# A change to a kernel

A Trainium2 kernel in raw Bass. Each change is traced through the code before it is run; then its result is given, and at the end why.

## The inputs

From the reference program:

~~~python
D_MODEL = 2048
BATCH = 1
SEQ = 256
DEPTH = 1
CHUNK = 64
D_MIX = D_MODEL
NORM_EPS = 1e-6
DSA_WIDTH = D_MIX // 2
DSA_HEAD_DIM = 128
DSA_HEADS = DSA_WIDTH // DSA_HEAD_DIM
IDX_HEADS = 16
IDX_DIM = 64
TOPK_MAX = 256
ROPE_THETA = 10000.0
RWKV_WIDTH = D_MIX - DSA_WIDTH
RWKV_HEAD_DIM = 64
RWKV_HEADS = RWKV_WIDTH // RWKV_HEAD_DIM
DECAY_LORA = 64
AICL_LORA = 64
GATE_LORA = 160
GN_EPS = 64e-5
N_GROUPS = 4
EXPERTS_PER_GROUP = 4
N_EXPERTS = N_GROUPS * EXPERTS_PER_GROUP
TOP_K_IN_GROUP = 2
D_EXPERT = 512
DSA_SPLITS = (DSA_WIDTH, DSA_WIDTH, DSA_WIDTH, IDX_HEADS * IDX_DIM, IDX_DIM, IDX_HEADS)
RWKV_SPLITS = (RWKV_WIDTH, DECAY_LORA, RWKV_WIDTH, RWKV_WIDTH, AICL_LORA, GATE_LORA)
DSA_COLS = sum(DSA_SPLITS)
RWKV_COLS = sum(RWKV_SPLITS)
IN_COLS = DSA_COLS + RWKV_COLS
DEPTH_2 = 2
HEAD_DIM = 128
EPS = 1e-6
DN_QK_HEADS = 8
DN_V_HEADS = 16
DN_DK = 128
DN_DV = 128
DN_CONV = 4
DN_CHUNK = 64
SW_HEADS = 8
SW_PATTERNS = ((128, 1), (512, 4), (2048, 16))
def setup_inputs(seed=0):
    out = dict(first_inputs(seed))
    for name, value in second_inputs(seed + 1).items():
        if name != "x":
            out[name + "_2"] = value
    return out
def setup_inputs(seed=0):
    import zlib
    import numpy as np
    out = dict(_drawn_inputs(seed))
    spreads = {}
    factors = {'q_gain': 4.986,
     'k_gain': 6.255,
     'k_k': 21.787,
     'ln_x_w': 12.994,
     'ln_x_b': 27.634,
     'b_route_group': 8.0,
     'b_route_expert': 23.059,
     'g_ffn': 4.313,
     'dn_norm_w_2': 23.272,
     'norm_w_2': 2.985}
    for name, (base, spread) in spreads.items():
        noise = np.random.default_rng([zlib.crc32(name.encode()), seed]).standard_normal(out[name].shape)
        drawn = base * np.exp(spread * noise) if base else spread * noise
        out[name] = __import__('jax').numpy.asarray(drawn.astype(out[name].dtype))
    for name, factor in factors.items():
        out[name] = (out[name] * factor).astype(out[name].dtype)
    return out
~~~

## The kernel

This version passes the check below. Parts that the changes do not touch are left out, as marked.

~~~python
import numpy as np
import concourse.bass as bass
from concourse import mybir
from concourse.alu_op_type import AluOpType as ALU
from contextlib import ExitStack
F32 = mybir.dt.float32
F32R = mybir.dt.float32r
ACT = mybir.ActivationFunctionType
AX = mybir.AxisListType.X
P = 128
S = 256
D = 2048
# ... lines 13 to 18 left out
DSA_H, IDX_H, RWKV_P, DN_H, SW_H = 8, 16, 8, 8, 8
# ... lines 20 to 28 left out
U_WOUT = U_T1 + 6 * RWKV_P - 6
# ... lines 30 to 48 left out
T1_AT = _consumed(2 * U_T1, [("F", 0), ("F", 1), ("W", 0), ("F", 2), ("F", 3), ("W", 1), ("F", 4), ("W", 2)] +
                  [("F", n) for n in range(5, 12)] + [("W", 3)], RWKV_P, 12, 0, 4)
# ... lines 51 to 61 left out
def _moe_halves():
# ... lines 63 to 69 left out
    return large[:alone] + [v for _, _, v in mixed] + others
# ... lines 71 to 97 left out
def program(nc, stream, x_in, vecs_in, c0_in, c1_in, c2_in, lora_in, route_in, rbias_in, out):
    ctx = ExitStack()
    with ctx:
# ... lines 101 to 112 left out
        h_hi, h_lo = h_both[:, 0, :, :], h_both[:, 1, :, :]
        y_both = sb("y_both", [P, 2, 24, S], F32R)
        y_hi, y_lo = y_both[:, 0, :, :], y_both[:, 1, :, :]
# ... lines 116 to 124 left out
        gp = ctx.enter_context(nc.psum_tensor("gp", [P, 3, 512], F32))
        pm = ctx.enter_context(nc.psum_tensor("pm", [P, 5, 512], F32))
# ... lines 127 to 156 left out
        s_evac = [sem(f"s_evac{k}") for k in range(3)]
# ... lines 158 to 164 left out
        EV_T1 = plus(EV_RW0, 2, 2, 2)
        EV_AB = plus(EV_T1, 6 * RWKV_P - 6, 4 * RWKV_P, 0)
# ... lines 167 to 198 left out
        (kraw, misc, dwda, dg1, mixd, qraw, t_1, t_2, krope, qrope, relu, isc, wtok, top8), _ = areas(
            L1, [(S,), (S + 1,), (S + 1,), (S + 1,), (S,), (2, S), (S,), (S,), (S,), (2, S), (2, 3 * P), (3 * P,), (NT, 16),
                 (NT, 8)])
        (r_raw, d_raw, r_S, r_lora), _ = areas(ARENA - 2051, [(3, S + 1), (3, S), (P,), (3 * P,)])
# ... lines 203 to 210 left out
        (r_C, r_al0), _ = areas(lw0, [(4, P), (4, P)])
        r_N = r_al0
        (r_gates,), _ = areas(lw0, [(2 * S,)])
# ... lines 214 to 226 left out
        (hf, n_rs, n_xg), _ = areas(0, [(KT, S), (S,), (12, S)])
        (rl, w16, w16b, m8, m8b, oneh, key, kmax, iota48, t4, ee, prod, ohord, prodr, rank, g1v, g4, e4, gs, pg, gr,
         prode, es, w16e, w16eb, m8e, m8be, w4, wd, ws, iota, htok, sel, sg, hef), _ = areas(
# ... lines 230 to 235 left out
        RT_PE = {"logits": 1, "logits_T": 2, "rows0": 3, "count": 4, "rank": 5, "rows1": 6, "rows2": 7, "rows3": 8, "rows4": 9,
# ... lines 237 to 240 left out
        s_rt_pe, s_rt_dv, s_rt_ac = sem("s_rt_pe"), sem("s_rt_dv"), sem("s_rt_ac")
        diag = hef.rearrange("p (t e c) -> p t e c", t=NT, e=4)
        (bce, y_st, t_st, u_st), _ = areas(0, [(EPG, S), (4 * DEXP,), (DEXP,), (DEXP,)])
# ... lines 244 to 269 left out
        (n_o,), _ = areas(n_end - 8 - 6 * P, [(4, P)])
        n_vn = n_gs.rearrange("p v (c t) -> p (v c) t", c=NT)
        assert n_end <= ARENA - 3084
        (n_raw, n_z, w_raw, w_v0, w_z), _ = areas(ARENA - 3084, [(4, S + 3), (2, S), (4, S), (S,), (S,)])
        n_at = L2 + 4 * S
        (n_al0,), _ = areas(n_at, [(4, P)])
        n_N, n_C = n_al0, n_E1
        n_yf = n_E2[:, :, :].rearrange("p (h c) t -> p h (c t)", h=2)
        (_, w_t2, w_qk, w_v, w_l0, w_l1, w_p0, w_p1, w_pT, w_nm, w_sum, w_yf, w_sg), w_end = areas(
            L2, [(4, S), (4, S), (4, S), (NT, P), (3 * P,), (3 * S,), (P,), (S,), (3, P), (NT,), (NT,), (S,), (S,)])
        assert w_end <= ARENA - 3084
        (q_b, q_c, q_cu, q_z, q_a), _ = areas(0, [(3, S), (3, S), (3, S + 2), (3, S), (3, S)])
# ... lines 282 to 290 left out
        def _(sp):
# ... lines 292 to 347 left out
        def _(pool):
# ... lines 349 to 375 left out
            for p in range(RWKV_P):
                rwkv(p, p == RWKV_P - 1)
# ... lines 378 to 384 left out
            def added(j, i):
                if (i, "F", 2 * j + 1) not in T2_AT:
                    return
                bank = 2 if j == 10 else 0
                pool.wait_ge(s_evac[bank], EV_T2[2] + i + 1 if bank else EV_T2[0] + 11 * i + min(j + 1, 11))
                G.tensor_tensor(fed(j), head[:, 0:S], head[:, S:2 * S], ALU.add).then_inc(sem("s_fed"), 1)
            def turn2(i, last=False):
# ... lines 392 to 400 left out
                pool.wait_ge(sem("s_fed"), 12 * i + 4)
                pool.wait_ge(s_inv, 9 * (i + RWKV_P) + 9)
                swapped(w_t2, w_raw, 16)
                for j in range(6, 12):
                    added(j, i)
            for i in range(DN_H):
                turn2(i, i == DN_H - 1)
            sum_blocks(3, SUMMED[3], ACC[3])
            pool.wait_ge(s_evac[0], EV_SC[0])
            pool.wait_ge(s_evac[1], EV_SC[1])
            pool.wait_ge(sem("s_hlo"), 4 * 4)
            G.memset(q_cu[:, :, 0:2], 0.0).then_inc(s_zero, 1)
            sum_blocks(4, SUMMED[4], ACC[4])
        def cut_parts(v, kind):
            if kind == "D":
                return [v.rearrange("p (t b c) -> p b t c", b=2, c=P)[:, b, :, :] for b in range(2)]
            return [v[:, b * SUB * P // 2:(b + 1) * SUB * P // 2] for b in range(2)]
        @block.tensor
        def _(pe):
            T = nc.tensor
            def half(out_ap, sub, i, step, hi, lo, kts, first, last, tiles=(0, SUB)):
                slot = sub % RING
                if tiles[0] == 0:
                    pe.wait_ge(s_lo, sub + 1 + step * i)
                for t in range(*tiles):
                    w = slice(t * P, (t + 1) * P)
                    o, k = out_ap[t] if isinstance(out_ap, list) else out_ap, kts[t]
                    T.matmul(o, w_hi[:, slot, w], hi[:, k, :], start=first[t], stop=False)
                    T.matmul(o, w_hi[:, slot, w], lo[:, k, :], start=False, stop=False)
                    ins = T.matmul(o, w_lo[:, slot, w], hi[:, k, :], start=False, stop=last[t])
                if tiles[1] == SUB:
                    ins.then_inc(s_sub, 1)
            def wide_half(bank, sub, i, step, both, kts, first, last, tiles=(0, SUB)):
                slot = sub % RING
                if tiles[0] == 0:
                    pe.wait_ge(s_lo, sub + 1 + step * i)
                for t in range(*tiles):
                    w = slice(t * P, (t + 1) * P)
                    T.matmul(bank.rearrange("p (a b) -> p a b", a=2), w_hi[:, slot, w], both[:, :, kts[t], :], start=first[t],
                             stop=False)
                    ins = T.matmul(bank[:, 0:S], w_lo[:, slot, w], both[:, 0, kts[t], :], start=False, stop=last[t])
                if tiles[1] == SUB:
                    ins.then_inc(s_sub, 1)
            def wide_unit(k, u, i, step, both):
                for hf_ in range(2):
                    wide_half(gp[:, k, :], 2 * u + hf_, i, 2 * step, both, [SUB * hf_ + t for t in range(SUB)],
                              [hf_ == 0 and t == 0 for t in range(SUB)], [hf_ == 1 and t == SUB - 1 for t in range(SUB)])
            def cut_half(o, n, kts, first, last):
                sub = 2 * U_MOE + n
                pe.wait_ge(sem("s_cut_lo"), CUT.index(n) + 1)
                if n < 2:
                    pe.wait_ge(sem("s_hlo"), 4 + 2 * n + 1)
                for t in range(SUB):
                    w = slice(t * P, (t + 1) * P)
                    if t == SUB // 2:
                        pe.wait_ge(s_lo, sub + 1)
                        if n < 2:
                            pe.wait_ge(sem("s_hlo"), 4 + 2 * n + 2)
                    T.matmul(o, w_hi[:, sub % RING, w], h_hi[:, kts[t], :], start=first and t == 0, stop=False)
                    T.matmul(o, w_hi[:, sub % RING, w], h_lo[:, kts[t], :], start=False, stop=False)
                    ins = T.matmul(o, w_lo[:, sub % RING, w], h_hi[:, kts[t], :], start=False, stop=last and t == SUB - 1)
                ins.then_inc(s_sub, 1)
            def unit(k, u, i, step, hi, lo):
                for hf_ in range(2):
                    half(gp[:, k, 0:S], 2 * u + hf_, i, 2 * step, hi, lo, [SUB * hf_ + t for t in range(SUB)],
                         [hf_ == 0 and t == 0 for t in range(SUB)], [hf_ == 1 and t == SUB - 1 for t in range(SUB)])
            def feed(n, i, u0, per, ev, tiles=(0, SUB)):
                j = n // 2
                k, first = j % 3, n % 2 == 0
                if first and tiles[0] == 0:
                    pe.wait_ge(s_evac[k], ev[k] + per // 3 * i + j // 3)
                half(gp[:, k, 0:S], 2 * u0 + n, i, 2 * per, h_hi, h_lo, [SUB * (n % 2) + t for t in range(SUB)],
                     [first and t == 0 for t in range(SUB)], [not first and t == SUB - 1 for t in range(SUB)], tiles)
            def norm_sum(n):
                pe.wait_ge(sem("s_acc"), ACC[n + 1])
                T.matmul(pm[:, 4, 0:S], ones[:, :], n_rs, start=True, stop=False)
                for at, (k, merges) in enumerate(PE_SUMS[n]):
                    if merges:
                        pe.wait_ge(sem("s_merged"), merges)
                    else:
# ... lines 481 to 486 stand in the diff
                    T.matmul(pm[:, 3, 0:S], w_hi[:, sub % RING, 0:P], w_hi[:, sub % RING, 0:S], start=True, stop=True)
            def first_unit(k, u, n):
                busy_until_norm(2 * u)
                for q in range(4):
                    hf_, cut = q // 2, q % 2 * SUB // 2
                    pe.wait_ge(sem("s_hlo"), 4 * n + q + 1)
                    half(gp[:, k, 0:S], 2 * u + hf_, 0, 0, h_hi, h_lo, [SUB * hf_ + t for t in range(SUB)],
                         [hf_ == 0 and t == 0 for t in range(SUB)], [hf_ == 1 and t == SUB - 1 for t in range(SUB)],
                         (cut, cut + SUB // 2))
            def transposes(pairs, s):
                for o, i_ in pairs:
                    ins = T.transpose(o, i_, ident)
                ins.then_inc(s, 1)
            def inverse(first, state, N, C, C0, it, fill, mid=None, after=None):
                top = slice(0, 64)
                C6 = C[top].rearrange("p a b -> p (a b)")
                for lv in range(7):
                    pe.wait_ge(s_inv, 9 * it + lv + 1)
                    for s_ in range(4):
                        if lv < 6:
                            ins = T.transpose(pm[:, 0, s_ * P:(s_ + 1) * P], (state if lv else first)[:, s_, :], ident)
                        else:
                            ins = T.transpose(pm[top, 0, s_ * 64:(s_ + 1) * 64], state[top, s_, 0:64], ident[top, 0:64])
                    ins.then_inc(s_trn, 1)
                    fill(2 * lv)
                    if lv == 6 and mid is not None:
                        mid()
                    pe.wait_ge(s_trno, 7 * it + lv + 1)
                    if lv < 6:
                        pe.wait_ge(s_blk, 6 * it + lv + 1)
                    for s_ in range(4):
                        if lv < 6:
                            ins = T.matmul(pm[:, 1, s_ * P:(s_ + 1) * P], (C if lv else C0)[:, s_, :], N[:, s_, :], start=True,
                                           stop=True)
                        else:
                            ins = T.matmul(pm[top, 1, s_ * 64:(s_ + 1) * 64], C6[:, s_ * 64:(s_ + 1) * 64], state[top, s_, 64:P],
                                           start=True, stop=True)
                    ins.then_inc(s_prod, 1)
                    fill(2 * lv + 1)
                    if after is not None:
                        after(lv)
            LAST_FOLD = (None, (gp[:, 0, :], pm[:, 2, :]), (gp[:, 1, :], gp[:, 2, :]), (gp[:, 0, :], pm[:, 2, :]))
            EIGHTH1 = {at: q for q, at in enumerate([0, 1, 2, 4, 5, 6, 7, 8, 9, 10, 11, 12])}
            EIGHTH2 = {at: q for q, at in enumerate([0, 2, 3, 4, 5, 6, 7, 8, 9, 10, 11, 12])}
            pe.wait_ge(s_zero, 1)
            norm_sum(0)
            for j in range(4):
                if j == 0:
                    first_unit(0, U_PRO, 0)
                else:
                    if j >= 3:
                        pe.wait_ge(s_evac[j % 3], EV_PRO[j % 3] + j // 3)
                    unit(j % 3, U_PRO + j, 0, 0, h_hi, h_lo)
                if j == 0:
                    pe.wait_ge(s_load, 16 * LOADS)
                    pe.wait_ge(s_evac[0], 1)
                    T.matmul(pm[:, 0, 0:S], con("perm_i"), kraw, start=True, stop=True).then_inc(sem("s_ix_rot"), 1)
                if j == 1:
                    pe.wait_ge(s_evac[1], 1)
                    transposes([(pm[:, 4, c * P:(c + 1) * P], misc[:, 1 + c * P:1 + (c + 1) * P]) for c in range(NT)],
                               sem("s_once_T"))
            def rotation(b):
                pe.wait_ge(s_evac[(4 + b) % 3], (4 + b) // 3 + 1)
                pe.wait_ge(sem("s_ix_rope"), 1 + b)
                T.matmul(pm[:, 0, 0:S], con("perm_i"), qraw[:, b % 2, :], start=True, stop=True).then_inc(sem("s_ix_rot"), 1)
            def scores(b):
                pe.wait_ge(sem("s_ix_rope"), 2 + b)
                if b:
                    pe.wait_ge(sem("s_ix_relu"), 2 * b)
                for qt in range(NT):
                    for hd in range(2):
                        rows = slice(64 * hd, 64 * hd + 64)
                        ins = T.matmul(pm[:, 2 + hd, SEEN[qt]], qrope[rows, b % 2, qt * P:(qt + 1) * P],
                                       krope[rows, 0:(qt + 1) * P], start=True, stop=True)
                        if qt == NT - 1:
                            ins.then_inc(sem("s_ix_sc"), 1)
            for b in range(IDX_H // 2 + 6):
                u = 4 + b
                pe.wait_ge(s_evac[u % 3], u // 3)
                for hf_ in range(2):
                    half(gp[:, u % 3, 0:S], 2 * (U_PRO + u) + hf_, 0, 0, h_hi, h_lo, [SUB * hf_ + t for t in range(SUB)],
                         [hf_ == 0 and t == 0 for t in range(SUB)], [hf_ == 1 and t == SUB - 1 for t in range(SUB)])
                    if 1 <= b <= IDX_H // 2:
                        (rotation, scores)[hf_](b - 1)
            def feed1(n, i, last, tiles=(0, SUB)):
                if last:
                    return
                first = n % 2 == 0
                if first and tiles[0] == 0:
                    pe.wait_ge(s_evac[0], EV_T1[0] + 6 * i + n // 2)
                half(gp[:, 0, 0:S], T1_AT[i, "F", n], 0, 0, h_hi, h_lo, [SUB * (n % 2) + t for t in range(SUB)],
                     [first and t == 0 for t in range(SUB)], [not first and t == SUB - 1 for t in range(SUB)], tiles)
            def fold1(i, w, banks, tiles=(0, SUB)):
                half([banks[t // 4][:, t // 2 % 2 * S:(t // 2 % 2 + 1) * S] for t in range(SUB)], T1_AT[i, "W", w], 0, 0, y_hi, y_lo,
                     [(i - 1, DSA_H + i - 1)[t % 2] for t in range(SUB)], [t % 2 == 0 for t in range(SUB)],
                     [t % 2 == 1 for t in range(SUB)], tiles)
            def fold1_piece(i, q):
                w, cut = 1 + q // 4, q % 4 * 2
                if cut == 0 and w == 1:
                    pe.wait_ge(s_evac[0], EV_T1[0] + 6 * i)
                elif cut == 0:
                    pe.wait_ge(s_evac[1], EV_T1[1] + 4 * (i - 1) + w - 1)
                if cut == 4 and w == 1:
                    pe.wait_ge(sem("s_rw_R"), 2 * i + 2)
                fold1(i, w, LAST_FOLD[w], (cut, cut + 2))
            def fold1_turn(i, w):
                if i and (i < RWKV_P - 1 or w == 0):
                    pe.wait_ge(s_evac[1], EV_T1[1] + 4 * (i - 1) + w)
                    pe.wait_ge(s_evac[2], EV_T1[2])
                    fold1(i, w, (gp[:, 1, :], gp[:, 2, :]))
            def feed1_eighth(at, i, last):
                if at in EIGHTH1:
                    q = EIGHTH1[at]
                    if last:
                        fold1_piece(i, q)
                    feed1(5 + q // 4, i, last, (q % 4 * 2, q % 4 * 2 + 2))
            def dsa(lv, i):
                if lv == 1:
                    pe.wait_ge(sem("s_rw_tok"), i + 1)
                    transposes([(pm[:, 4, c * P:(c + 1) * P], d_raw[:, 2, c * P:(c + 1) * P]) for c in range(NT)],
                               sem("s_at_vT"))
                if lv == 2:
                    pe.wait_ge(sem("s_at_v"), i + 1)
                    pe.wait_ge(sem("s_at_qk"), i + 1)
                    for qt in range(NT):
                        ins = T.matmul(pm[:, 4, SEEN[qt]], d_qk[:, 0, qt * P:(qt + 1) * P], d_qk[:, 1, 0:(qt + 1) * P],
                                       start=True, stop=True)
                    ins.then_inc(sem("s_ds_sc"), 1)
                if lv == 6:
                    pe.wait_ge(sem("s_at_pTo"), i + 1)
                    T.matmul(pm[:, 4, 0:P], d_v[:, 0, :], d_pT[:, 0, :], start=True, stop=True)
                    T.matmul(pm[:, 4, P:S], d_v[:, 0, :], d_pT[:, 1, :], start=True, stop=False)
                    T.matmul(pm[:, 4, P:S], d_v[:, 1, :], d_pT[:, 2, :], start=False, stop=True).then_inc(sem("s_at_o"), 1)
            def dsa_turned(i):
                pe.wait_ge(sem("s_at_pr"), i + 1)
                transposes([(pm[:, 3, k * P:(k + 1) * P], d_pr[:, k * P:(k + 1) * P]) for k in range(3)], sem("s_at_pT"))
            def rwkv(p, last=False):
                pe.wait_ge(sem("s_rw_lw"), 16 * p + 16)
                T.matmul(pm[:, 0, 0:S], r_lora[0:64, 0:P], tanh_a[0:64, :], start=True, stop=True)
                T.matmul(pm[:, 1, 0:S], r_lora[64:P, 0:P], tanh_a[64:P, :], start=True, stop=True)
                T.matmul(pm[:, 2, 0:S], r_lora[:, P:2 * P], sig1, start=True, stop=False)
                T.matmul(pm[:, 2, 0:S], r_lora[0:32, 2 * P:3 * P], sig2[0:32, :], start=False,
                         stop=True).then_inc(sem("s_lora_in"), 1)
                feed1(0, p, last)
                feed1(1, p, last)
# ... lines 632 to 639 stand in the diff
                if last:
                    fold1_turn(p, 0)
                feed1(3, p, last)
                fold1_turn(p, 1)
                feed1(4, p, last)
                pe.wait_ge(sem("s_rw_ops"), p + 1)
                transposes([(pm[:, 3, 0:P], r_mix[:, 2, 0:P]), (pm[:, 3, P:2 * P], r_mix[:, 2, P:S]),
                            (pm[:, 3, 2 * P:3 * P], r_bt[:, 0:P]), (pm[:, 3, 3 * P:4 * P], r_kt[:, 0:P])], sem("s_rw_tT"))
                pe.wait_ge(sem("s_rw_g"), p + 1)
                for c in range(NT):
                    cols = slice(c * P, (c + 1) * P)
                    for hd in range(2):
                        rows = slice(64 * hd, 64 * hd + 64)
                        T.matmul(pm[:, hd, c * P:(c + 1) * P], r_bt[rows, cols], r_at[rows, cols], start=True, stop=True)
                    for hd in range(2):
                        rows = slice(64 * hd, 64 * hd + 64)
                        ins = T.matmul(pm[:, hd, (2 + c) * P:(3 + c) * P], r_kt[rows, cols], r_at[rows, cols], start=True,
                                       stop=True)
                        if c == NT - 1:
                            ins.then_inc(sem("s_rw_mA"), 1)
                pe.wait_ge(sem("s_qk_rv"), p + 1)
                for c in range(NT):
                    cols = slice(c * P, (c + 1) * P)
                    for hd in range(2):
                        rows = slice(64 * hd, 64 * hd + 64)
                        T.matmul(pm[:, (2, 4)[hd], c * P:(c + 1) * P], r_bt[rows, cols], r_rt[rows, cols], start=True, stop=True)
                    for hd in range(2):
                        rows = slice(64 * hd, 64 * hd + 64)
                        ins = T.matmul(pm[:, (2, 4)[hd], (2 + c) * P:(3 + c) * P], r_kt[rows, cols], r_rt[rows, cols], start=True,
                                       stop=True)
                        if c == NT - 1:
                            ins.then_inc(sem("s_rw_mR"), 1)
                fold1_turn(p, 2)
                pe.wait_ge(sem("s_rw_R"), 2 * p + 1)
                def fill(at):
                    feed1_eighth(at, p, last)
                    if at == 2:
                        pe.wait_ge(sem("s_rw_R"), 2 * p + 2)
                inverse(r_Y, r_Y, r_N, r_C, r_C, p, fill, lambda: dsa_turned(p), lambda lv: dsa(lv, p))
                pe.wait_ge(s_inv, 9 * p + 9)
                for c in range(NT):
                    if c:
                        pe.wait_ge(sem("s_rw_S"), p + 1)
                    for hd in range(2):
                        o = slice(c * P + 64 * hd, c * P + 64 * hd + 64)
                        if c:
                            T.matmul(pm[:, 3, o], r_at[:, P:S], r_S[:, 64 * hd:64 * hd + 64], start=True, stop=False)
                        ins = T.matmul(pm[:, 3, o], r_Aak[:, 2 * hd + c, :], r_tok[:, c, 64 * hd:64 * hd + 64],
                                       start=c == 0, stop=True)
                    ins.then_inc(sem("s_rw_mrhs"), 1)
                    if c == 0:
                        pe.wait_ge(s_y, Y_T1 + 2 * p + 1)
                        feed1(8, p, last)
                    pe.wait_ge(sem("s_rw_rhs"), NT * p + c + 1)
                    for hd in range(2):
                        o = slice(c * P + 64 * hd, c * P + 64 * hd + 64)
                        ins = T.matmul(pm[:, 4, o], r_Y[:, 2 * hd + c, :], r_rhs[:, c, 64 * hd:64 * hd + 64], start=True,
                                       stop=True)
                    ins.then_inc(sem("s_rw_mU"), 1)
                    feed1(9 + c, p, last)
                    pe.wait_ge(sem("s_rw_U"), NT * p + c + 1)
                    if c == 0:
                        T.matmul(pm[:, 0, 0:P], r_tok[:, 2, :], r_U[:, 0, :], start=True, stop=False)
                        T.matmul(pm[:, 0, 0:P], r_tok[:, 3, :], r_tok[:, 0, :], start=False,
                                 stop=True).then_inc(sem("s_rw_mS"), 1)
                    for hd in range(2):
                        o = slice(c * P + 64 * hd, c * P + 64 * hd + 64)
                        v = slice(64 * hd, 64 * hd + 64)
                        if c:
                            T.matmul(pm[:, 1, o], r_rt[:, P:S], r_S[:, v], start=True, stop=False)
                        T.matmul(pm[:, 1, o], r_R[:, hd, c, :], r_U[:, c, v], start=c == 0, stop=False)
                        ins = T.matmul(pm[:, 1, o], r_R[:, hd, 2 + c, :], r_tok[:, c, v], start=False, stop=True)
                ins.then_inc(sem("s_rw_my"), 1)
                pe.wait_ge(sem("s_rw_yt"), p + 1)
                if last:
                    pe.wait_ge(s_evac[1], EV_T1[1] + 4 * (p - 1) + 4)
                transposes([(pm[:, 2, c * P:(c + 1) * P], r_X[:, c, :]) for c in range(NT)], sem("s_rw_yT"))
                feed1(11, p, last)
                pe.wait_ge(sem("s_rw_yTo"), p + 1)
                T.matmul(pm[:, 3, 0:S], con("heads"), r_X[:, 2:4, :].rearrange("p a b -> p (a b)"), start=True, stop=True)
                T.matmul(pm[:, 3, S:2 * S], con("heads"), r_D[:, 2, :], start=True, stop=True).then_inc(sem("s_rw_mean"), 1)
                fold1_turn(p, 3)
                pe.wait_ge(sem("s_rw_yc2"), p + 1)
                T.matmul(pm[:, 4, 0:S], con("heads"), r_Y[:, 2:4, :].rearrange("p a b -> p (a b)"), start=True,
                         stop=True).then_inc(sem("s_rw_var"), 1)
            pe.wait_ge(sem("s_lora_in"), 4)
            for p in range(RWKV_P):
                rwkv(p, p == RWKV_P - 1)
            def logits(q):
                pe.wait_ge(s_evac[1], EV_T1[1] + 4 * (RWKV_P - 1) + max(q + 1, 2))
# ... lines 730 to 735 stand in the diff
                    pe.wait_ge(sem("s_rt_in"), 1)
                    logits(0)
                pe.wait_ge(s_evac[1], EV_T1[1] + 4 * (RWKV_P - 1) + (w if w == 3 else 0))
                fold1(RWKV_P, w, ((gp[:, 1, :], gp[:, 2, :]), (pm[:, 0, :], pm[:, 1, :]), (pm[:, 2, :], pm[:, 3, :]),
                                  (gp[:, 1, :], gp[:, 2, :]))[w])
            logits(1)
            logits(2)
            norm_sum(1)
            logits(3).then_inc(s_rt_pe, 1)
            htok_bank = [gp[:, 0, :], gp[:, 1, :], gp[:, 2, :], pm[:, 4, :], pm[:, 0, :], pm[:, 3, :], pm[:, 0, :], pm[:, 3, :]]
            def token_rows(b):
                pe.wait_ge(sem("s_hf"), 4 + b % 4 + 1)
                if b >= 6:
                    pe.wait_ge(s_rt_ac, RT_AC[f"rows{b - 2}"])
# ... lines 750 to 760 stand in the diff
            T.matmul(pm[:, 2, 64:68], con("incl"), oneh[:, 0, :], start=True, stop=True)
# ... lines 762 to 768 stand in the diff
                    return
                half(o, sub, 0, 0, h_hi, h_lo, [SUB * hf_ + t for t in range(SUB)],
                     [hf_ == 0 and t == 0 for t in range(SUB)], [hf_ == 1 and t == SUB - 1 for t in range(SUB)])
            def down(sub, e, k, o):
                hed_hi, hed_lo = [v.rearrange("p (b c) -> p b c", b=4) for v in he_halves[e]]
                cut = sub - 2 * U_MOE in CUT
                if cut:
                    pe.wait_ge(sem("s_cut_lo"), CUT.index(sub - 2 * U_MOE) + 1)
                else:
                    pe.wait_ge(s_lo, sub + 1)
                if k >= 2:
                    pe.wait_ge(sem("s_me_dn"), k - 1)
                for b in range(2):
                    ob = o[:, b * S:(b + 1) * S]
                    if cut and b:
                        pe.wait_ge(s_lo, sub + 1)
                    for t in range(4):
                        w = slice((2 * t + b) * P, (2 * t + b + 1) * P)
                        T.matmul(ob, w_hi[:, sub % RING, w], hed_hi[:, t, :], start=t == 0, stop=False)
                        T.matmul(ob, w_hi[:, sub % RING, w], hed_lo[:, t, :], start=False, stop=False)
                        ins = T.matmul(ob, w_lo[:, sub % RING, w], hed_hi[:, t, :], start=False, stop=t == 3)
                ins.then_inc(s_sub, 1)
            def packed(sub, hf_, out_ap, src_hi, src_lo, k0, first, last):
                pe.wait_ge(s_lo, sub + 1)
                for r in range(2):
                    k = k0 + 2 * hf_ + r
                    w = slice(4 * r * P, 4 * (r + 1) * P)
                    T.matmul(out_ap, src_hi[:, k, :], w_hi[:, sub % RING, w], start=k == first, stop=False)
                    T.matmul(out_ap, src_hi[:, k, :], w_lo[:, sub % RING, w], start=False, stop=False)
                    ins = T.matmul(out_ap, src_lo[:, k, :], w_hi[:, sub % RING, w], start=False, stop=k == last)
                ins.then_inc(s_sub, 1)
            def stacked(sub, hf_, out_ap, both, k0, first, last):
                pe.wait_ge(s_lo, sub + 1)
                for r in range(2):
                    k = k0 + 2 * hf_ + r
                    w = slice(4 * r * P, 4 * (r + 1) * P)
                    if k == first:
                        T.matmul(out_ap, both[:, k, :], w_hi[:, sub % RING, w], start=True, stop=False)
                    ins = T.matmul(out_ap[0:64], both[:, k, 0:64], w_lo[:, sub % RING, w], start=False, stop=False)
                    if k != first:
                        ins = T.matmul(out_ap, both[:, k, :], w_hi[:, sub % RING, w], start=False, stop=k == last)
                ins.then_inc(s_sub, 1)
            def weights_by_slot():
                pe.wait_ge(s_rt_dv, RT_DV["diag"])
                pe.wait_ge(s_rt_ac, RT_AC["rows7"])
                for tt in range(NT):
                    T.matmul((pm[:, 0, :], pm[:, 2, :])[tt], ones[:, :], diag[:, tt, :, :].rearrange("p e c -> p (e c)"),
                             start=True, stop=True).then_inc(s_rt_pe, 1)
                for j in range(3):
                    for tt in range(NT):
                        ins = T.matmul(pm[:, 3, S + 4 * j:S + 4 * j + 4], sel[:, tt, j, :], w4[:, tt, :], start=tt == 0,
                                       stop=tt == NT - 1)
                for j in range(3):
                    bank = pm[:, 1, j * S:(j + 1) * S] if j < 2 else pm[:, 3, 0:S]
                    for tt in range(NT):
                        ins = T.transpose(bank[:, tt * P:(tt + 1) * P], sel[:, tt, j, :], ident)
                ins.then_inc(s_rt_pe, 1)
            def gather_two(part):
                pe.wait_ge(s_rt_ac, RT_AC["slots"])
                if part:
                    pe.wait_ge(sem("s_gat"), 4)
                for b in range(4):
                    for q in range(2):
                        kt = 8 * part + 2 * b + q
                        for tt in range(NT):
                            ins = T.matmul(pm[:, b, q * S:(q + 1) * S], htok[:, tt, kt, :],
                                           sel[:, tt, 0:2, :].rearrange("p j c -> p (j c)"), start=tt == 0, stop=tt == NT - 1)
                    ins.then_inc(sem("s_gt"), 1)
            def gather_third(r):
                if r == 0:
                    pe.wait_ge(sem("s_me_up"), DENSE)
                else:
                    pe.wait_ge(sem("s_gat"), 8 + r)
                for q in range(4):
                    for tt in range(NT):
                        ins = T.matmul(pm[:, 4, q * P:(q + 1) * P], htok[:, tt, 4 * r + q, :], sel[:, tt, 2, :], start=tt == 0,
                                       stop=tt == NT - 1)
                ins.then_inc(sem("s_gt"), 1)
            def scatter(j, kts, bank):
                for q, kt in enumerate(kts):
                    o, w = bank[:, q * S:(q + 1) * S], slice(kt * P, (kt + 1) * P)
# ... lines 850 to 867 left out
            def turned_small(e):
# ... lines 869 to 871 left out
                bank = pm[:, 3, :] if e < 2 * EPG - 1 else gp[:, 1, :]
                for k in range(4):
                    ins = T.transpose(bank[:, k * P:k * P + 64], u_st[0:64, k * P:(k + 1) * P], ident[0:64, 0:64])
# ... lines 875 to 979 left out
            for j in range(6):
                pe.wait_ge(s_evac[j % 3], EV_DN0[j % 3] + j // 3)
                unit(j % 3, U_DN0 + j, 0, 0, h_hi, h_lo)
# ... lines 983 to 985 left out
            def feed2(n, i, tiles=(0, SUB)):
# ... lines 987 to 989 left out
                bank = 2 if j == 10 else 0
                if first and tiles[0] == 0:
                    if bank:
# ... lines 993 to 996 left out
                wide_half(gp[:, bank, :], T2_AT[i, "F", n], 0, 0, h_both, [SUB * (n % 2) + t for t in range(SUB)],
                     [first and t == 0 for t in range(SUB)], [not first and t == SUB - 1 for t in range(SUB)], tiles)
            def fold2(i, w, bank, tiles=(0, SUB)):
                at = [SUB * w + t for t in range(SUB)]
                half([bank(a // 6)[:, a // 3 % 2 * S:(a // 3 % 2 + 1) * S] for a in at], T2_AT[i, "W", w], 0, 0, y_hi, y_lo,
# ... lines 1002 to 1018 left out
            def delta(i):
# ... lines 1020 to 1052 left out
                inverse(n_A, n_Y, n_N, n_C, n_A, i + RWKV_P, fill)
                pe.wait_ge(s_inv, 9 * (i + RWKV_P) + 9)
# ... lines 1055 to 1114 left out
            pe.wait_ge(sem("s_rw_lw"), 16 * RWKV_P + 16)
# ... lines 1116 to 1158 left out
        def _(act):
# ... lines 1160 to 1187 left out
            def norm(n, last=False, mid=None):
# ... lines 1189 to 1193 left out
                for q in range(4):
                    act.wait_ge(sem("s_hf"), 4 * n + q + 1)
                    A.activation(h_hi[:, 4 * q:4 * q + 4, :], hf[:, 4 * q:4 * q + 4, :], ACT.Copy).then_inc(sem("s_hhi"), 1)
# ... lines 1197 to 1262 left out
            def dsa(lv, i):
# ... lines 1264 to 1268 left out
                if lv == 6:
# ... lines 1270 to 1272 left out
                    A.activation(y_hi[:, i, :], pm[:, 4, 0:S], ACT.Copy).then_inc(s_yhi, 1)
# ... lines 1274 to 1283 left out
            def rwkv(p, last=False):
                for k in range(3):
                    act.wait_ge(s_evac[k], EV_T1[k] + (6 * p if k == 0 else 0))
# ... lines 1287 to 1351 left out
                A.activation(y_hi[:, p + DSA_H, :], r_sq, ACT.Copy).then_inc(s_yhi, 1)
# ... lines 1353 to 1355 left out
            for p in range(RWKV_P):
                chain.turn(2, lambda i: rwkv(i, i == RWKV_P - 1), p)
            for w in range(4):
                fold1(RWKV_P, w, True)
# ... lines 1360 to 1362 left out
                act.wait_ge(s_evac[1], EV_T1[1] + 4 * (RWKV_P - 1) + w + 1)
# ... lines 1364 to 1368 left out
            def high(q):
                act.wait_ge(sem("s_hf"), 4 + q + 1)
                A.activation(h_hi[:, 4 * q:4 * q + 4, :], hf[:, 4 * q:4 * q + 4, :], ACT.Copy).then_inc(sem("s_hhi"), 1)
            def token_rows(b):
                act.wait_ge(s_rt_pe, RT_PE[f"rows{b}"])
                bank = (gp[:, 0, :], gp[:, 1, :], gp[:, 2, :], pm[:, 4, :], pm[:, 0, :], pm[:, 3, :], pm[:, 0, :], pm[:, 3, :])[b]
                A.activation(htok[:, b // 4, 4 * (b % 4):4 * (b % 4) + 4, :].rearrange("p k c -> p (k c)"), bank,
# ... lines 1376 to 1417 left out
            def high_small(e):
                act.wait_ge(sem("s_me_tr"), e - EPG + 1)
                bank = pm[:, 3, :] if e < 2 * EPG - 1 else gp[:, 1, :]
                A.activation(he_st[:, e % 2, :, 0:64], bank.rearrange("p (b c) -> p b c", b=4)[:, :, 0:64],
# ... lines 1422 to 1528 left out
            def take2(j, i):
# ... lines 1530 to 1534 left out
                bank = 2 if j == 10 else 0
                A.activation(head[:, 0:2 * S], gp[:, bank, :], ACT.Copy).then_inc(s_evac[bank], 1)
# ... lines 1537 to 1541 left out
            def delta(i):
# ... lines 1543 to 1582 left out
                solver(n_Y, n_C, i + RWKV_P, between)
# ... lines 1584 to 1602 left out
                act.wait_ge(sem("s_ho_rv"), RWKV_P + i + 1)
# ... lines 1604 to 1607 left out
                act.wait_ge(sem("s_yf"), RWKV_P + 2 * i + 1)
                A.activation(y_hi[:, 2 * i:2 * i + 2, :], n_yf, ACT.Copy).then_inc(s_yhi, 1)
            def swa(i):
# ... lines 1611 to 1632 left out
                act.wait_ge(sem("s_yf"), RWKV_P + 2 * i + 2)
                A.activation(y_hi[:, i + 16, :], w_yf, ACT.Copy).then_inc(s_yhi, 1)
# ... lines 1635 to 1640 left out
            for w, (first, count) in enumerate(FOLD2):
# ... lines 1642 to 1648 left out
                else:
                    square(first, count)
# ... lines 1651 to 1663 left out
            def shortconv(i):
                for n in range(12):
# ... lines 1666 to 1671 left out
                    if j == 3:
# ... lines 1673 to 1675 left out
                        A.activation(y_hi[:, 3 * i + bb, :], q_a[:, bb, :], ACT.Copy).then_inc(s_yhi, 1)
# ... lines 1677 to 1682 left out
        def _(dve):
# ... lines 1684 to 1703 left out
            def norm(n, gain, last=False, mid=None):
# ... lines 1705 to 1717 left out
                def lowered(q):
                    dve.wait_ge(sem("s_hhi"), 4 * n + q + 1)
                    lower(h_lo[:, 4 * q:4 * q + 4, :], h_hi[:, 4 * q:4 * q + 4, :], hf[:, 4 * q:4 * q + 4, :], sem("s_hlo"))
# ... lines 1721 to 1841 left out
            def dsa(lv, i):
# ... lines 1843 to 1863 left out
                if lv == 6:
                    dve.wait_ge(s_yhi, Y_T1 + 2 * i)
                    lower(y_lo[:, i, :], y_hi[:, i, :], pm[:, 4, 0:S], s_y)
# ... lines 1867 to 1887 left out
            def rwkv(p, last=False):
                for j in range(3):
                    dve.wait_ge(s_evac[j], EV_T1[j] + (6 * p - 3 if j == 0 and p else 0))
# ... lines 1891 to 1997 left out
                lower(y_lo[:, p + DSA_H, :], y_hi[:, p + DSA_H, :], r_sq, s_y)
                if p < RWKV_P - 2:
# ... lines 2000 to 2003 left out
            for p in range(RWKV_P):
                chain.turn(16, lambda i: rwkv(i, i == RWKV_P - 1), p)
            for w in range(3):
                fold1(RWKV_P, w)
                folded1(RWKV_P, w, (gp[:, 1:3, :], pm[:, 0:2, :], pm[:, 2:4, :])[w])
            fold1(RWKV_P, 3)
            link(merge(1, 12, 8, 10, 2))
            merge(1, 12, 8, 9, 1).then_inc(sem("s_merged"), 1)
            dve.wait_ge(s_sub, T1_AT[RWKV_P, "W", 3] + 1)
# ... lines 2013 to 2039 left out
            def lowered(q):
                dve.wait_ge(sem("s_hhi"), 4 + q + 1)
                lower(h_lo[:, 4 * q:4 * q + 4, :], h_hi[:, 4 * q:4 * q + 4, :], hf[:, 4 * q:4 * q + 4, :], sem("s_hlo"))
# ... lines 2043 to 2059 left out
            dve.wait_ge(s_rt_pe, RT_PE["count"])
# ... lines 2061 to 2129 left out
            def scattered(n, kt, bank):
                dve.wait_ge(sem("s_sct"), n + 1)
                xs = x[:, kt:kt + 2, :].rearrange("p a b -> p (a b)")
                V.tensor_tensor(xs, xs, bank, ALU.add).then_inc(sem("s_xs"), 1)
# ... lines 2134 to 2137 left out
            def low_small(e):
                dve.wait_ge(sem("s_st_ac"), ST_AC["low_in", e - EPG])
                bank = pm[:, 3, :] if e < 2 * EPG - 1 else gp[:, 1, :]
                lower(he_st[:, e % 2, :, 64:P], he_st[:, e % 2, :, 0:64],
                      bank.rearrange("p (b c) -> p b c", b=4)[:, :, 0:64], sem("s_st_dv"))
# ... lines 2143 to 2281 left out
            def folded2(i, w, banks):
                if i:
                    dve.wait_ge(s_sub, T2_AT[i, "W", w] + 1)
                    first, count = FOLD2[w]
                    xs = x[:, first:first + count, :]
# ... lines 2287 to 2289 left out
            def delta(i):
# ... lines 2291 to 2352 left out
                dve.wait_ge(s_trno, 7 * (i + RWKV_P) + 1)
                masked(n_Y, n_N, i + RWKV_P, 0)
# ... lines 2355 to 2361 left out
                solver(n_Y, n_N, i + RWKV_P, slot)
# ... lines 2363 to 2380 left out
                dve.wait_ge(sem("s_ho_rs"), RWKV_P + i + 1)
# ... lines 2382 to 2390 left out
                lower(y_lo[:, 2 * i:2 * i + 2, :], y_hi[:, 2 * i:2 * i + 2, :], n_yf, s_y)
            def swa(i):
# ... lines 2393 to 2429 left out
                lower(y_lo[:, i + 16, :], y_hi[:, i + 16, :], w_yf, s_y)
# ... lines 2431 to 2462 left out
            def shortconv(i):
                for n in range(12):
# ... lines 2465 to 2478 left out
                    if j == 3:
# ... lines 2480 to 2482 left out
                        lower(y_lo[:, 3 * i + bb, :], y_hi[:, 3 * i + bb, :], q_a[:, bb, :], s_y)
# ... lines 2484 to 2488 left out
def _constants():
# ... lines 2490 to 2516 left out
    def pack(values, order):
        return np.concatenate([np.asarray(values[n], np.float32) for n, _ in order], 1)
# ... lines 2519 to 2525 left out
def _stream(a):
# ... lines 2527 to 2537 left out
    for j, m in enumerate((r, kr, vr, q, k, v)):
        b = _blocks(m)
        put(U_RW0 + j, b[:1])
        for i in range(RWKV_P - 1):
            for n in range(2):
                put_half(T1_AT[i, "F", 2 * j + n], [b[i + 1, :, SUB * n + t] for t in range(SUB)])
    for i in range(1, RWKV_P + 1):
# ... lines 2545 to 2577 left out
def _vectors(a):
# ... lines 2579 to 2595 left out
    return np.ascontiguousarray(np.concatenate([got[n] for n, _ in _VEC], 1))
def _lora(a):
# ... lines 2598 to 2600 left out
    return np.ascontiguousarray(np.stack([np.concatenate([m[:, P * p:P * (p + 1)] for m in (wa, g[:128], g2)], 1)
                                          for p in range(RWKV_P)]))
# ... lines 2603 to 2623 left out
~~~

## The check

Each version is built for the chip and then run in the instruction-level simulator with its race detector on. The run must end, and the outputs must be finite and agree with the reference within bounds. A version can fail by a data race, a semaphore race, a deadlock, NaN or inf, wrong values, a read of memory that it has not written, or a refusal by the build. The simulator fills memory that was never written with NaN and refuses most reads of bytes that still belong to an earlier tile. The race detector takes semaphore waits and drains, with what follows from them, as order. Queue order serves between TensorE's matmuls and transposes, except in the row-tile case below; on another engine it does not order a compute instruction's write after an earlier compute instruction's read, whatever the distance. It also counts as data races, when nothing orders them, two engines on one PSUM bank and 32-partition quadrant, reads included; two matmuls from different row tiles of one tiling mode into one bank and quadrant; and two Pool instructions in which different Q7 cores both read or both write the same 16 partitions, the cores being counted from each operand's start partition. A wait on an engine's compute instruction covers its earlier compute instructions. Most reads of SBUF or PSUM bytes last written under another tensor's name are refused, padding included.

## Change 1, to the kernel above

~~~diff
--- before.py
+++ after.py
@@ -481,6 +481,9 @@
                         pe.wait_ge(sem("s_sq"), KT * n + k + 1)
                     ins = T.matmul(pm[:, 4, 0:S], ones[:, :], hf[:, k, :], start=False, stop=at == len(PE_SUMS[n]) - 1)
                 ins.then_inc(sem("s_nsum"), 1)
+            def keep_busy(bank, operand, count):
+                for _ in range(count):
+                    T.matmul(bank[:, 0:S], operand[:, 0, 0:P], operand[:, 0, :], start=True, stop=True)
             def busy_until_norm(sub):
                 pe.wait_ge(s_lo, sub + 1)
                 for _ in range(22):
@@ -632,8 +635,12 @@
                 pe.wait_ge(s_y, Y_T1 + 2 * p)
                 if not last:
                     fold1_turn(p, 0)
+                if p == 0 or last:
+                    keep_busy(pm[:, 3, :], h_hi, 26 if last else 8)
                 pe.wait_ge(sem("s_rw_kk2"), p + 1)
                 T.matmul(pm[:, 3, 0:S], con("heads"), r_sq, start=True, stop=True).then_inc(sem("s_rw_kkn"), 1)
+                if p == 0:
+                    keep_busy(pm[:, 4, :], h_hi, 16)
                 feed1(2, p, last)
                 pe.wait_ge(sem("s_qk_sq"), p + 1)
                 T.matmul(pm[:, 4, :], ones[:, :], d_sq, start=True, stop=True).then_inc(sem("s_qk_ss"), 1)
@@ -730,6 +737,8 @@
                 for kt in range(4 * q, 4 * q + 4):
                     ins = T.matmul(pm[0:20, 1, 0:S], route[:, kt, :], x[:, kt, :], start=kt == 0, stop=kt == KT - 1)
                 return ins
+            pe.wait_ge(s_evac[1], EV_T1[1] + 4 * (RWKV_P - 1))
+            keep_busy(gp[:, 1, :], h_hi, 22)
             pe.wait_ge(s_y, Y_T2)
             for w in range(4):
                 if w == 3:
@@ -750,11 +759,13 @@
                 for k in range(4):
                     ins = T.transpose(htok_bank[b][:, k * P:(k + 1) * P], hf[:, 4 * (b % 4) + k, (b // 4) * P:(b // 4 + 1) * P], ident)
                 ins.then_inc(s_rt_pe, 1)
+            keep_busy(pm[:, 3, :], y_hi, 8)
             pe.wait_ge(sem("s_rt_in"), 3)
             for tt in range(NT):
                 ins = T.transpose(pm[:, 2, 32 * tt:32 * tt + 20], lgs[:, tt * P:(tt + 1) * P], ident[0:20, 0:20])
             ins.then_inc(s_rt_pe, 1)
             token_rows(0)
+            keep_busy(pm[:, 3, :], y_hi, 8)
             pe.wait_ge(s_rt_dv, RT_DV["oneh"])
             T.matmul(pm[:, 1, 0:4], ones[:, :], oneh[:, 0, :], start=True, stop=False)
             T.matmul(pm[:, 1, 0:4], ones[:, :], oneh[:, 1, :], start=False, stop=True).then_inc(s_rt_pe, 1)
@@ -762,7 +773,10 @@
             T.matmul(pm[:, 2, 68:72], con("incl"), oneh[:, 1, :], start=True, stop=False)
             T.matmul(pm[:, 2, 68:72], ones[:, :], oneh[:, 0, :], start=False, stop=True).then_inc(s_rt_pe, 1)
             for b in range(1, 4):
+                if b >= 2:
+                    keep_busy(pm[:, 3, :], y_hi, (9, 4)[b - 2])
                 token_rows(b)
+            keep_busy(pm[:, 3, :], y_hi, 4)
             def column(sub, hf_, o):
                 if sub - 2 * U_MOE in CUT:
                     cut_half(o, sub - 2 * U_MOE, [SUB * hf_ + t for t in range(SUB)], hf_ == 0, hf_ == 1)
~~~

### Trace

1. Hunks, in order.
 - A: adds `keep_busy(bank, operand, count)`. It issues `count` matmuls into `bank[:, 0:S]`, with `operand[:, 0, 0:P]` stationary, `operand[:, 0, :]` moving, start and stop True, and no increment.
 - B: in `rwkv`, for p == 0 (8) or last (26), into pm bank 3 from `h_hi`, before the `s_rw_kk2` wait. For p == 0 only, 16 into pm bank 4 after the `s_rw_kkn` matmul.
 - C: before the final folds, a wait on `s_evac[1]` and 22 into gp bank 1 from `h_hi`.
 - D: 8 into pm bank 3 from `y_hi` before the `s_rt_in` wait, and 8 more after `token_rows(0)`.
 - E: in the loop b = 1..3, 9 before b = 2 and 4 before b = 3, then 4 after the loop, all pm bank 3 from `y_hi`.

2. Legality of A. `h_hi` is `h_both[:, 0, :, :]` and `y_hi` is `y_both[:, 0, :, :]`; `y_both` is F32R, and both already serve as matmul moving operands in `half`. K = 128, M = 128, N = 256: the output is 1 KiB of one 2 KiB bank, in fp32. The banks passed (`pm[:, 3, :]`, `pm[:, 4, :]`, `gp[:, 1, :]`) are 2-D, so `[:, 0:S]` is valid. `h_hi` as stationary is a new role, but `packed` does the same with `src_hi`. The inputs to these products are finite split activations. Legal.

3. Semaphore counts. `keep_busy` increments nothing, so `s_rt_pe`, `s_sub` and `s_rw_kkn` keep their values. The one new wait is `s_evac[1] >= EV_T1[1] + 4 * (RWKV_P - 1)`, that is +28. The w = 0 trip of the next loop waits for exactly that value, with `(w if w == 3 else 0)`. Could hoisting it above `s_y >= Y_T2` deadlock? Evacuation 28 belongs to the last piece of `fold1_piece`, issued inside `rwkv(7)` and so earlier on PE. `rwkv(7)` itself already waits for `EV_T1[1] + 4 * (p - 1) + 4`, which is +28, before the `s_rw_yT` transposes. The new wait is met on arrival. No deadlock.

4. Hunk C, gp bank 1. Is a reader still in it? Folds of turns 1..7 give 4 x 7 = 28 evacuations, and the last user of gp 1 in `LAST_FOLD` is w = 2, before the 28th. The w = 3 fold uses gp 0 and pm 2. The next write to gp 1 is fold w = 0 on PE, a start=True write after the burst in queue order. No accumulation group is open there. Closed by the +28 wait.

5. Hunk B, last, pm bank 3. Earlier contents at p = 6: the `heads` matmuls of `s_rw_mean` fill 0:S and S:2S. Could a reader of either half be running when PE enters `rwkv(7)`? The line just above the burst is `pe.wait_ge(s_y, Y_T1 + 2 * p)`, +14. Increments come as one from `dsa` at lv 6 and one from `rwkv`, per turn; `feed1(8, ...)` waits for +2p+1, which fits. So +14 is `lower(y_lo[:, p + DSA_H, :], ..., r_sq, s_y)` of p = 6. That instruction takes `r_sq`, the finished head, which needs both the mean and the second product, and `y_hi`, which ACT writes from the same `r_sq`. Both readers are therefore behind the wait. The earlier `s_at_pT` contents of bank 3 were overwritten by `s_rw_mrhs` and then the mean in passing order. Between this wait and `s_rw_kk2` no other user of bank 3 is printed, and `fold1_turn(7, 0)` comes later in gp 1 and gp 2. The burst precedes the kkn matmul, so no live result is lost.

6. Hunk B, p = 0, pm bank 3. The previous writer is `scores(7)`, hd = 1, in `pm[:, 2 + hd, ...]`. PE waits `s_ix_relu` only to 2 x 7 = 14, so the final relu reads are not covered by that semaphore. What covers them? PE runs units b = 9..13, each behind `s_evac`, then `pe.wait_ge(sem("s_lora_in"), 4)`, then `feed1(0, 0)` with `s_evac[0] >= EV_T1[0]`. The relu body and evacuation loop are left out, so the engine order there cannot be read directly. The existing `T.matmul(pm[:, 2, 0:S], r_lora...)` already reuses bank 2, the hd = 0 bank of the same pair, after those lora waits. The burst stands later still, after `EV_T1[0]`, which counts every preceding evacuation of gp 0. A wait on an engine's compute instruction covers that engine's earlier compute instructions, so a relu queued before those evacuations is covered. Small residue only.

7. Row tiles for step 6. `scores` with hd = 1 uses K = 64 at rows 64..127 into bank 3; the burst is a full 128-row matmul. That is another tiling mode, and several full matmuls and waits stand between. No conflict follows from the check's rule.

8. Hunk B, p = 0, pm bank 4. Earlier uses are the norm sum and the `misc` transposes of `s_once_T`. Is the copy of the transposed weights done? `wtok` weights the index scores, and the burst is behind `s_rw_kk2 >= 1`, which belongs to head work long after the scoring. The next bank-4 writer is `T.matmul(pm[:, 4, :], ones, d_sq)` on PE, start=True over the whole bank. A read of live bank-4 data in between would need a PE producer, and none is printed. Bank 3's kkn result is not touched by writes to bank 4.

9. `h_hi` as operand in B and C. Written by `norm(0)` under that name; `first_unit` waits on `s_hlo`, which follows `s_hhi`. The next writer is ACT `high(q)` behind `s_hf >= 4 + q + 1`. The hf values of norm 1 need the sum finished by `norm_sum(1)`, issued after C on PE. The write after read is ordered.

10. Hunks D and E, pm bank 3. The previous writer is fold w = 2, into `pm[:, 2, :]` and `pm[:, 3, :]`, read by DVE `folded1(RWKV_P, 2, pm[:, 2:4, :])`. Fold w = 3 waits `s_evac[1] >= ... + 3`, which counts w = 0, 1 and 2, so the read is over before D. Next use: `htok_bank[5]` and `[7]` are bank 3, but these trips run only b = 0..3, on gp 0, gp 1, gp 2 and pm 4. Router results sit in pm 1 (logits, count) and pm 2 (`lgs` transposes, rank). So bank 3 has no reader and no live data through the last burst of 4. The start=True bit clearing touches bank 3 only.

11. The router's `s_rt_pe` waits. A burst between `token_rows` calls only delays PE; `RT_PE` values are unchanged and no other engine waits for a burst. A wait on a later PE increment covers the bursts.

12. `y_hi[:, 0, :]` in D and E. Written by ACT in `dsa` for i = 0 and read by fold w = 0 of turn 1, so it is initialised under its own name. Could something overwrite it during routing? `htok`, `sel` and the router scratch are carved with `areas(...)`, while `y_both` has its own `sb` allocation. The printed later writers of `y_hi` are `delta`, `swa` and `shortconv`, in later sections. Where `he_halves` lives is left out, but expert activations need `column` results, which PE issues after the last burst. The order holds either way.

13. Weighing. Every burst goes to a bank whose last reader is behind a wait already passed, leaves no result to be consumed, and uses initialised operands. The riskiest access is the p = 0 burst in pm bank 3, ahead of `s_rw_kk2`, against the last index relu; `s_evac[0] >= EV_T1[0]` is the line expected to close it. The forecast is that the version passes.

Verdict before the run: it passes the check (chance of passing: 88 in 100).

### Result

The version passed the check. It also gave the right result on a Trainium2 chip.

## Why change 1 passed

A near version failed with a data race:

~~~text
PsumBankConflict: PSUM bank conflict (core 0): Activation READ(pm) and the earlier PE WRITE(pm) both use PSUM bank 7, partitions 0-31, and nothing orders them: the earlier instruction is PE instruction #4814 and engine Activation is only synchronized with PE instructions through #4810.
Prior Instruction I-8575 :  PE Matmult out=[dt.float32@pm_set+2048:[[2560, 128], [1, 256]]] in=[dt.float32r@y_both_set:[[12288, 128], [1, 256]], dt.float32r@y_both_set:[[12288, 128], [1, 128]]] start_tensor_calc=True stop_tensor_calc=True tile_size=(128, 128) tile_position=(0, 0) 
[cut]
~~~

From that version to this one:

~~~diff
--- before.py
+++ after.py
@@ -777,5 +777,5 @@
                     keep_busy(pm[:, 3, :], y_hi, (9, 4)[b - 2])
                 token_rows(b)
-            keep_busy(pm[:, 4, :], y_hi, 4)
+            keep_busy(pm[:, 3, :], y_hi, 4)
             def column(sub, hf_, o):
                 if sub - 2 * U_MOE in CUT:
~~~

The place easiest to break is the last burst, `keep_busy(pm[:, 3, :], y_hi, 4)`, right after `token_rows(3)`. `htok_bank` gives trips 0 to 3 the banks gp 0, gp 1, gp 2 and pm 4. ACT copies each bank to `htok` behind `act.wait_ge(s_rt_pe, RT_PE[f"rows{b}"])`. That wait covers the transposes; `keep_busy` increments nothing, so no burst after them is covered.

The near version wrote the four matmuls to `pm[:, 4, :]`, the bank ACT was about to read. The message fits: the output offset 2048 is 4 x 512. Bank 7 is pm 4, if gp's three banks come first. ACT is synchronized through PE #4810 and the named write is #4814, exactly four later. The rule, stated by the check and by the Trainium skill's PSUM page, is that two engines on one bank and quadrant need an order, reads included.

Bank 3 has no pending reader there. The final fold w = 2 filled it for DVE, and PE has since waited for `s_evac[1]` at `EV_T1[1] + 28 + 3`. Its next use for token rows is `htok_bank[5]`, outside `range(1, 4)`. The checker and the chip both passed this version.

The trace in hindsight. The forecast was right. Step 10 decided it: it put the token rows of trips 0 to 3 on gp 0, gp 1, gp 2 and pm 4, and found pm 3 free through the last burst. Recounted: evacuations 28 (24 + 1 + 3), `s_y` +14, `s_ix_relu` 14, all as written.

Steps 6 and 8 rest on left-out relu, lora and weight-copy code. Step 10 rests on the unseen increment in `folded1`, and step 12 leaves the place of `he_halves` open. The pass settles steps 6, 8 and 10 for the checker. Step 13 ranked the p = 0 burst riskiest; the near version shows that the last burst was one bank index from a conflict.

To carry over. When filler matmuls that increment nothing are added after a PE result, check that their PSUM bank is not one another engine still has to read: that reader's wait covers only the result, not the filler behind it.
